# A change to a kernel

A Trainium2 kernel in Tile. Each change is traced through the code before it is run; then its result is given, and at the end why.

## The inputs

From the reference program:

~~~python
D_MODEL = 1024
BATCH = 1
SEQ = 512
DEPTH = 2
N_MIXERS = 2
EXPAND = 2
D_INNER = EXPAND * D_MODEL
M_HEADS = 4
M_HEAD_DIM = D_INNER // M_HEADS
CONV_WIDTH = 4
G_HEADS = 4
G_KEY_DIM = D_INNER // 2
G_KEY_HEAD = G_KEY_DIM // G_HEADS
G_VAL_HEAD = D_INNER // G_HEADS
G_GATE_RANK = 16
G_GATE_TAU = 16.0
G_IN_WIDTH = 2 * G_KEY_DIM + 2 * D_INNER + G_GATE_RANK
CHUNK = 64
NORM_EPS = 1e-6
N_MLSTM_LAYERS = (DEPTH + 1) // 2
N_GLA_LAYERS = DEPTH // 2
kernel_name = 'hybrid_mlstm_gla_sandwich'
_drawn_inputs = setup_inputs
def setup_inputs(seed: int = 0) -> dict:
    key = jax.random.key(seed)
    ks = jax.random.split(key, 24)
    nA, nB, E, D = N_MLSTM_LAYERS, N_GLA_LAYERS, D_INNER, D_MODEL
    def nrm(k, shape, scale=1.0):
        return jax.random.normal(k, shape, jnp.float32) * scale
    f_bias = jnp.linspace(3.0, 6.0, M_HEADS, dtype=jnp.float32)[None, :] + nrm(ks[10], (nA, M_HEADS), 0.1)
    i_bias = nrm(ks[11], (nA, M_HEADS), 0.1)
    return {
        'x': nrm(ks[0], (BATCH, SEQ, D)),
        'pre_norm_w': 1.0 + nrm(ks[1], (DEPTH, D), 0.02),
        'post_norm_w': 1.0 + nrm(ks[2], (DEPTH, D), 0.02),
        'm_w_in': nrm(ks[3], (nA, D, 2 * E), D ** -0.5),
        'm_conv_w': nrm(ks[4], (nA, CONV_WIDTH, E), CONV_WIDTH ** -0.5),
        'm_conv_b': nrm(ks[5], (nA, E), 0.02),
        'm_wq': nrm(ks[6], (nA, M_HEADS, M_HEAD_DIM, M_HEAD_DIM), M_HEAD_DIM ** -0.5),
        'm_wk': nrm(ks[7], (nA, M_HEADS, M_HEAD_DIM, M_HEAD_DIM), M_HEAD_DIM ** -0.5),
        'm_wv': nrm(ks[8], (nA, M_HEADS, M_HEAD_DIM, M_HEAD_DIM), M_HEAD_DIM ** -0.5),
        'm_w_gate': nrm(ks[9], (nA, 3 * E, 2 * M_HEADS), 0.1 * (3 * E) ** -0.5),
        'm_b_gate': jnp.concatenate([i_bias, f_bias], axis=-1),
        'm_norm_w': 1.0 + nrm(ks[12], (nA, E), 0.02),
        'm_skip': 1.0 + nrm(ks[13], (nA, E), 0.02),
        'm_w_out': nrm(ks[14], (nA, E, D), E ** -0.5),
        'g_w_in': nrm(ks[15], (nB, D, G_IN_WIDTH), D ** -0.5),
        'g_w_gate_up': nrm(ks[16], (nB, G_GATE_RANK, G_KEY_DIM), G_GATE_RANK ** -0.5),
        'g_b_gate': nrm(ks[17], (nB, G_KEY_DIM), 0.1),
        'g_norm_w': 1.0 + nrm(ks[18], (nB, E), 0.02),
        'g_w_out': nrm(ks[19], (nB, E, D), E ** -0.5),
    }
def setup_inputs(seed=0):
    import zlib
    import numpy as np
    out = dict(_drawn_inputs(seed))
    spreads = {}
    factors = {}
    for name, (base, spread) in spreads.items():
        noise = np.random.default_rng([zlib.crc32(name.encode()), seed]).standard_normal(out[name].shape)
        drawn = base * np.exp(spread * noise) if base else spread * noise
        out[name] = __import__('jax').numpy.asarray(drawn.astype(out[name].dtype))
    for name, factor in factors.items():
        out[name] = (out[name] * factor).astype(out[name].dtype)
    return out
~~~

## The kernel

This version passes the check below.

~~~python
from contextlib import ExitStack
import numpy as np
import concourse.bass as bass
import concourse.tile as tile
from concourse import mybir
from concourse._compat import with_exitstack
F32 = mybir.dt.float32
F32R = mybir.dt.float32r
I32 = mybir.dt.int32
AF = mybir.ActivationFunctionType
ALU = mybir.AluOpType
AX = mybir.AxisListType
P = 128
T = 512
D = 1024
E = 2048
KD = D // P
KE = E // P
NH = 4
HT = 4
EPS = 1e-6
NEG = -1.0e30
OFF = [0, 512, 896, 1152]
WID = [512, 384, 256, 128]
SW = 1280
PV_PRE = 0
PV_POST = 16
PV_CW = 32
PV_CB = 96
PV_MNW = 112
PV_SKIP = 128
PV_GB = 144
PV_GNW = 152
PV_BI = 168
PV_BF = 169
NPV = 170
MAX_HALF = 32.0
NT2 = 63
LA = 2
def exact_scores(nc, A, G, qraw, kraw, sq, masks, tmps, pss, mm, lvl_masks):
    for i in range(2):
        nc.sync.dma_start(masks[i], lvl_masks[i])
    e, sc = tmps
    for h in range(NH):
        nc.vector.memset(A[h], 0.0)
        for lv, half in enumerate([256, 128, 64, 32, 16, 8, 4, 2, 1, 0]):
            for i in range(2):
                g, q, k = (z[2 * h + i] for z in (G, qraw, kraw))
                if half == 0:
                    nc.vector.tensor_copy(sq[i], q)
                    nc.vector.tensor_copy(sq[2 + i], k)
                    continue
                gb = g.rearrange("p (b t) -> p b t", t=2 * half)
                nc.vector.tensor_sub(e.rearrange("p (b t) -> p b t", t=2 * half), gb,
                                     gb[:, :, half - 1:half].broadcast_to(list(gb.shape)))
                nc.scalar.activation(e, e, AF.Abs)
                nc.scalar.activation(e, e, AF.Exp, scale=-1.0 / 16)
                nc.vector.tensor_mul(sq[i], q, e)
                nc.vector.tensor_mul(sq[2 + i], k, e)
            if half >= P:
                for sb in range(4):
                    s0 = sb * P
                    if s0 % (2 * half) >= half:
                        continue
                    t0 = s0 - s0 % (2 * half) + half
                    ps = pss[sb % 2]
                    for i in range(2):
                        mm(ps[:, 0:half], sq[2 + i][:, s0:s0 + P], sq[i][:, t0:t0 + half], i == 0, i == 1)
                    a0 = OFF[sb] + t0 - s0
                    nc.scalar.mul(A[h][:, a0:a0 + half], ps[:, 0:half], 1.0 / 16)
                continue
            m = masks[(lv - 2) // 4][:, (lv - 2) % 4 * P:((lv - 2) % 4 + 1) * P]
            for sb in range(4):
                ps = pss[sb % 2]
                sl = slice(sb * P, (sb + 1) * P)
                for i in range(2):
                    mm(ps[:, 0:P], sq[2 + i][:, sl], sq[i][:, sl], i == 0, i == 1)
                nc.scalar.mul(sc[:, sl], ps[:, 0:P], 1.0 / 16)
                nc.vector.copy_predicated(A[h][:, OFF[sb]:OFF[sb] + P], m, sc[:, sl])
@with_exitstack
def tile_mlstm_gla(ctx, tc, xT, pvec, cst, wg, wgv, w_min, w_qk, w_v, w_mout,
                   w_gqk, w_gr, w_gu, w_gv, w_gz, w_gout, lvl_masks, outT):
    nc = tc.nc
    cp = ctx.enter_context(tc.tile_pool(name="cp", bufs=1))
    wp = ctx.enter_context(tc.tile_pool(name="wp", bufs=3))
    tp = ctx.enter_context(tc.tile_pool(name="tp", bufs=1))
    dp = ctx.enter_context(tc.tile_pool(name="dp", bufs=1, space=bass.MemoryType.DRAM))
    pp = ctx.enter_context(tc.tile_pool(name="pp", bufs=1, space=bass.MemoryType.PSUM))
    ctx.enter_context(tc.manual_schedule(engines={mybir.EngineType.PE, mybir.EngineType.Activation,
                                                  mybir.EngineType.DVE}))
    def t2(name, dt=F32):
        return tp.tile([P, T], dt, tag="t2", bufs=NT2, name=name)
    def t2s(name, n, dt=F32):
        return [t2(f"{name}{i}", dt) for i in range(n)]
    def t5(name, dt=F32):
        return tp.tile([P, SW], dt, tag="t5", bufs=7, name=name)
    def psum(name):
        return pp.tile([P, T], F32, tag="ps", bufs=8, name=name)
    def mm(out, lhsT, rhs, start, stop):
        nc.tensor.matmul(out, lhsT=lhsT, rhs=rhs, start=start, stop=stop)
    HALF = [slice(0, T // 2), slice(T // 2, T)]
    FULL = slice(0, T)
    table = [None]
    def use(name):
        if table[0] != name:
            nc.scalar.preload_act_table_set(name)
            table[0] = name
    LNEXP, SILU = "natural_log_exp_and_others", "silu_and_others"
    def split(hi, lo, src):
        nc.scalar.copy(hi, src)
        nc.vector.tensor_sub(lo, src, hi.bitcast(F32))
    jobs, laters, steps, spare = [], [], [], []
    def job(fn, *srcs, n=1, b=0, la=LA):
        jobs.append((fn, srcs, n, b, la))
    def later(k, fn):
        laters.append([k, fn])
    def load_raw(src):
        raw = wp.tile([P, 1024], F32, tag="raw", name="raw")
        nc.sync.dma_start(raw, src)
        return raw
    def split_chunk(raw, kind):
        if kind == "ring":
            hi = wp.tile([P, 1024], F32R, tag="whi", name="whi")
            lo = wp.tile([P, 1024], F32R, tag="wlo", name="wlo")
        elif kind == "keep":
            hi, lo = t5("khi", F32R)[:, 0:1024], t5("klo", F32R)[:, 0:1024]
        else:
            hi, lo = t2s("khi", 2, F32R), t2s("klo", 2, F32R)
            for i in range(2):
                split(hi[i], lo[i], raw[:, i * T:(i + 1) * T])
            return hi, lo
        split(hi, lo, raw)
        return [hi[:, 0:T], hi[:, T:]], [lo[:, 0:T], lo[:, T:]]
    def part(w, off, n):
        return w[off // T][:, off % T:off % T + n]
    def run_jobs():
        srcs = [x for j in jobs for x in j[1]]
        raws, ready, used = [], [], 0
        for fn, ss, n, b, la in jobs:
            used += len(ss)
            while len(ready) < min(used + la, len(srcs)):
                while len(raws) < min(len(ready) + 3, len(srcs)):
                    raws.append(load_raw(srcs[len(raws)][0]))
                i = len(ready)
                ready.append(split_chunk(raws[i], srcs[i][1]))
            due = [x for x in laters if x[0] <= 1]
            for x in laters:
                x[0] -= 1
            for x in due:
                laters.remove(x)
                x[1]()
            for _ in range(n):
                if steps:
                    steps.pop(0)()
            for _ in range(b):
                if spare:
                    spare.pop(0)()
            fn(*ready[used - len(ss):used])
        assert not steps and not laters and not spare
        jobs.clear()
    ring = lambda ap: (ap, "ring")
    keep = lambda ap: (ap, "keep")
    use(SILU)
    xt = t2s("x", KD)
    pv = cp.tile([P, NPV], F32, name="pv")
    nc.scalar.dma_start(pv, pvec)
    def col(i, rows=P):
        return pv[0:rows, i:i + 1]
    raw0 = [wp.tile([P, 1024], F32, tag="raw", name="raw") for _ in range(2)]
    cs = cp.tile([P, 4 * P + 20], F32, name="cs")
    def load_half(i, j):
        sl = slice(j * T, (j + 1) * T)
        nc.sync.dma_start(raw0[i][:, sl], w_min[i][:, sl])
    for k in range(KD):
        nc.sync.dma_start(xt[k], xT[k * P:(k + 1) * P])
        if k < 2:
            load_half(k, 0)
        elif k == 3:
            load_half(0, 1)
            load_half(1, 1)
    nc.sync.dma_start(cs, cst)
    ident = cs[:, 0:P]
    ones_f = cs[:, P:2 * P]
    selg = cs[:, 3 * P:4 * P]
    csr = cp.tile([P, 3 * P + 20], F32R, name="csr")
    ident_r = csr[:, 0:P]
    ones_r = csr[:, P:2 * P]
    mneg_r = csr[:, 2 * P:3 * P]
    sel_r = csr[:, 3 * P:3 * P + 20]
    epst = cp.tile([P, 1], F32, name="epst")
    nc.vector.memset(epst, EPS)
    tiny = cp.tile([P, 1], F32, name="tiny")
    nc.vector.memset(tiny, 1e-37)
    warm = t2("warm", F32R)
    nc.vector.memset(warm.bitcast(F32), 0.0)
    wps = psum("warm")
    for _ in range(9):
        mm(wps, warm[:, 0:P], warm, True, True)
    def rstd_of(acc, n, sl=FULL):
        ps = psum("ssq")[:, sl]
        mm(ps, ones_f, acc[:, sl], True, True)
        rs = t2("rs")
        use(LNEXP)
        nc.scalar.activation(rs[:, sl], ps, AF.Ln, bias=epst, scale=1.0 / n)
        nc.scalar.activation(rs[:, sl], rs[:, sl], AF.Exp, scale=-0.5)
        return rs
    def add_square(acc, src, sl=FULL, eng=nc.vector):
        sq = t2("sq")
        nc.scalar.square(sq[:, sl], src)
        if acc is None:
            return sq
        eng.tensor_add(acc[:, sl], acc[:, sl], sq[:, sl])
        return acc
    def proj(ps, chunk, rhi, rlo, start=True, stop=True, sl=FULL):
        whi, wlo = chunk
        n = len(rhi)
        for k in range(n):
            wh, wl = part(whi, k * P, P), part(wlo, k * P, P)
            mm(ps, wh, rhi[k][:, sl], start and k == 0, False)
            mm(ps, wh, rlo[k][:, sl], False, False)
            mm(ps, wl, rhi[k][:, sl], False, stop and k == n - 1)
    def natural(pss, chunk, base, lhi, llo, total):
        whi, wlo = chunk
        for kk in range(2):
            k = base + kk
            wh, wl = whi[kk], wlo[kk]
            for st in range(4):
                tb = slice(st * P, (st + 1) * P)
                mm(pss[st], lhi[k][:, tb], wh, k == 0, False)
                mm(pss[st], lhi[k][:, tb], wl, False, False)
                mm(pss[st], llo[k][:, tb], wh, False, k == total - 1)
    ghi, glo = t2s("ghi", KD, F32R), t2s("glo", KD, F32R)
    first = []
    fps = [psum(f"u0{i}") for i in range(2)]
    def first_mm(i, k):
        (whi, wlo), ps = first[i], fps[i]
        wh, wl = part(whi, k * P, P), part(wlo, k * P, P)
        mm(ps, wh, ghi[k], k == 0, False)
        mm(ps, wh, glo[k], False, False)
        mm(ps, wl, ghi[k], False, k == KD - 1)
    def split_half(raw, hl, i):
        sl = slice(i * T, (i + 1) * T)
        split(hl[0][:, sl], hl[1][:, sl], raw[:, sl])
    wfirst = [[wp.tile([P, 1024], F32R, tag=t, name=t) for t in ("whi", "wlo")] for _ in range(2)]
    first = [[[w[:, 0:T], w[:, T:]] for w in hl] for hl in wfirst]
    for k in range(KD):
        nc.scalar.activation(ghi[k], xt[k], AF.Identity, scale=col(PV_PRE + k))
        nc.vector.scalar_tensor_tensor(glo[k], xt[k], col(PV_PRE + k), ghi[k].bitcast(F32),
                                       op0=ALU.mult, op1=ALU.subtract)
        if k < 2:
            split_half(raw0[k], wfirst[k], 0)
        elif k == 3:
            for i in range(2):
                split_half(raw0[i], wfirst[i], 1)
        first_mm(0, k)
        if k:
            for kk in ((0, 1) if k == 1 else (k,)):
                first_mm(1, kk)
    nc.vector.tensor_copy(csr[:, 0:3 * P], cs[:, 0:3 * P])
    nc.vector.tensor_copy(csr[:, 3 * P:], cs[:, 4 * P:])
    wgs = t2("wgs")[:, 0:256].rearrange("p (a b) -> p a b", b=8)
    wgr = t2("wgr", F32R).rearrange("p (a b) -> p a b", b=16)
    nc.scalar.dma_start(wgs, wg)
    hhi, hlo = t2s("hhi", KD, F32R), t2s("hlo", KD, F32R)
    uc_d = dp.tile([KE, P, T], F32, name="uc_d")
    gacc = psum("gacc")
    gcount = [0]
    def gate_add(w, hi, lo):
        for r in (hi, lo):
            mm(gacc[0:16, :], w, r, gcount[0] == 0, False)
            gcount[0] += 1
    vg = cp.tile([P, NH, 4, 8], F32, name="vg")
    vmean = cp.tile([P, 4 * NH], F32, name="vmean")
    def v_gate_load(h, g):
        st["wv", h, g] = t2("wv")
        nc.sync.dma_start(st["wv", h, g], wgv[h, g:g + 1, :].broadcast_to([P, T]))
    def v_gate(h, g, i):
        j, w, o = t2("vp"), st["wv", h, g], vg[:, h, i, g:g + 1]
        if (g + i) % 2 and (h < NH - 1 or g < 4):
            nc.gpsimd.tensor_mul(j, V[h][i], w)
            later(2, lambda: nc.scalar.activation(j, j, AF.Copy, accum_out=o))
        else:
            nc.vector.scalar_tensor_tensor(j, V[h][i], 1.0, w, op0=ALU.mult, op1=ALU.mult, accum_out=o)
        if i == 3 and g + 4 < 8:
            v_gate_load(h, g + 4)
    def v_gates(h):
        for g in range(4):
            v_gate_load(h, g)
        spare.extend([lambda g=g, i=i: v_gate(h, g, i) for g in range(8) for i in range(4)])
    def v_gates_end():
        for h in range(1, NH):
            nc.vector.tensor_add(vg[:, 0], vg[:, 0], vg[:, h])
        for i in range(4):
            mm(gacc[0:8, i * P:(i + 1) * P], vg[:, 0, i, :], ident, False, i == 3)
    A = [None] * NH
    V = [None] * NH
    st = {}
    uh, ul, ch, cl, q, kq = ({} for _ in range(6))
    def u_split(n, src):
        uh[n], ul[n] = t2("uhi", F32R), t2("ulo", F32R)
        split(uh[n], ul[n], src)
    def u_conv(n, src):
        c = t2("conv")
        nc.scalar.activation(c, src, AF.Identity, bias=col(PV_CB + n), scale=col(PV_CW + 48 + n))
        for j in range(1, 4):
            nc.vector.scalar_tensor_tensor(c[:, j:], src[:, 0:T - j], col(PV_CW + 16 * (3 - j) + n),
                                           c[:, j:], op0=ALU.mult, op1=ALU.add)
        def act():
            uc = t2("uc")
            use(SILU)
            nc.scalar.activation(uc, c, AF.Silu)
            ch[n], cl[n] = t2("chi", F32R), t2("clo", F32R)
            split(ch[n], cl[n], uc)
            us = t2("us")
            nc.scalar.mul(us, uc, col(PV_SKIP + n))
            nc.sync.dma_start(uc_d[n], us)
        later(1, act)
    def u_scaled(ns, pss):
        us = t2s("u32", len(ns))
        for u, ps in zip(us, pss):
            nc.vector.tensor_mul(u, ps, st["rsx"])
        for n, u in zip(ns, us):
            u_split(n, u)
        steps.extend([lambda n=n, u=u: u_conv(n, u) for n, u in zip(ns, us)])
    def h_step(ks):
        hs = t2s("hf", len(ks))
        for k, hf in zip(ks, hs):
            nc.vector.scalar_tensor_tensor(hf, xt[k], col(PV_PRE + k), st["rsx"], op0=ALU.mult, op1=ALU.mult)
        for k, hf in zip(ks, hs):
            split(hhi[k], hlo[k], hf)
    def u_job(n):
        def run(chunk):
            ps = psum("u")
            if n < 4:
                proj(ps, chunk, ghi, glo)
                fps.append(ps)
            else:
                proj(ps, chunk, hhi, hlo)
                u_split(n, ps)
                u_conv(n, ps)
            if n == 2:
                acc = None
                for k in range(KD):
                    acc = add_square(acc, xt[k])
                st["accx"] = acc
            if n == 3:
                st["rsx"] = rstd_of(st["accx"], D)
                u_scaled(range(4), fps)
                steps.extend([lambda k=k: h_step((k, k + 1)) for k in range(0, KD, 2)])
        job(run, ring(w_min[n]), b=3)
    def v_evac(h, pss):
        V[h] = t2s(f"V{h}", 4)
        for i in range(4):
            nc.scalar.activation(V[h][i], pss[i], AF.Copy, accum_out=vmean[:, 4 * h + i:4 * h + i + 1])
        c = vmean[:, 4 * h:4 * h + 4]
        nc.vector.tensor_scalar_mul(c, c, -1.0 / T)
        v_gates(h)
    def v_job(h, c):
        def run(chunk):
            if c == 0:
                st["v"] = [psum("v") for _ in range(4)]
            pss = st["v"]
            natural(pss, chunk, 2 * c, [uh[4 * h + i] for i in range(4)], [ul[4 * h + i] for i in range(4)], 4)
            if c == 1:
                later(2 if h else 1, lambda: v_evac(h, pss))
        job(run, ring(w_v[2 * h + c]), n=1, b=4)
    def qk_job(h, which, c):
        d = (q, kq)[which]
        def run(chunk):
            whi, wlo = chunk
            for e in range(2):
                n = 4 * h + 2 * c + e
                ps = psum("qk")
                for k in range(4):
                    wh, wl = part(whi, k * 256 + e * P, P), part(wlo, k * 256 + e * P, P)
                    mm(ps, wh, ch[4 * h + k], k == 0, False)
                    mm(ps, wh, cl[4 * h + k], False, False)
                    mm(ps, wl, ch[4 * h + k], False, k == 3)
                d[n] = t2("qkh", F32R), t2("qkl", F32R)
                split(*d[n], ps)
            def gates():
                for e in range(2):
                    n = 4 * h + 2 * c + e
                    gate_add(wgr[:, 16 * which + n, :], *d[n])
            later(2 if h else 3, gates)
        job(run, ring(w_qk[which, 2 * h + c]), n=1, b=(1, 4, 4, 6)[h])
    def score(h):
        A[h] = t5(f"A{h}")
        for sb in range(4):
            ps = psum("sc")
            ts = slice(sb * P, T)
            sl = slice(sb * P, (sb + 1) * P)
            o = ps[:, 0:WID[sb]]
            for i in range(4):
                n = 4 * h + i
                mm(o, kq[n][0][:, sl], q[n][0][:, ts], i == 0, False)
                mm(o, kq[n][0][:, sl], q[n][1][:, ts], False, False)
                mm(o, kq[n][1][:, sl], q[n][0][:, ts], False, i == 3)
            nc.scalar.mul(A[h][:, OFF[sb]:OFF[sb] + WID[sb]], o, float(T) ** -0.5)
    zs = [None] * KE
    znext = [0]
    raw_z = []
    def z_job(n=1, b=0, early=False):
        i = znext[0]
        znext[0] += 1
        def run(chunk):
            ps = psum("z")
            proj(ps, chunk, *((ghi, glo) if early else (hhi, hlo)))
            def evac():
                zs[i] = t2(f"z{i}")
                if early:
                    nc.vector.tensor_mul(zs[i], ps, st["rsx"])
                else:
                    nc.scalar.copy(zs[i], ps)
                raw_z.append(i)
            later(1, evac)
        job(run, ring(w_min[16 + i]), n=n, b=b)
    def silu_z():
        use(SILU)
        for i in raw_z:
            nc.scalar.activation(zs[i], zs[i], AF.Silu)
        raw_z.clear()
    nc.scalar.copy(wgr[:, :, 0:8], wgs)
    nc.vector.tensor_sub(wgr[:, :, 8:16], wgs, wgr[:, :, 0:8].bitcast(F32))
    for h in range(NH):
        for i in range(4):
            if 4 * h + i >= 2:
                u_job(4 * h + i)
        if h == 0:
            for _ in range(2):
                z_job(n=2, early=True)
        for c in range(2):
            v_job(h, c)
        if h:
            job(lambda h=h: score(h - 1), b=8)
        for which in range(2):
            for c in range(2):
                qk_job(h, which, c)
    R16 = 16
    br = tp.tile([P, T], F32R, tag="br", name="br")
    ac = cp.tile([P, 4 * R16], F32, name="ac")
    g = {}
    def rows(name):
        g[name] = t2(name)[0:R16, :]
        return g[name]
    def gates1():
        v_gates_end()
        nc.vector.memset(br.bitcast(F32), 0.0)
        nc.vector.memset(rows("zr"), 0.0)
        nc.scalar.copy(rows("gs"), gacc[0:16, :])
    def gates2():
        ips, fps = psum("ips"), psum("fps")
        mm(fps[0:R16, :], selg[0:16, 16:32], g["gs"], True, True)
        mm(ips[0:R16, :], selg[0:16, 0:16], g["gs"], True, True)
        gi, ab, lf = rows("gi"), rows("ab"), rows("lf")
        nc.scalar.activation(ab, fps[0:R16, :], AF.Abs, bias=col(PV_BF, R16))
        nc.vector.tensor_scalar(lf, fps[0:R16, :], scalar1=col(PV_BF, R16), scalar2=0.0,
                                op0=ALU.add, op1=ALU.min)
        use(LNEXP)
        nc.scalar.activation(ab, ab, AF.Exp, scale=-1.0)
        nc.scalar.activation(ab, ab, AF.Ln, bias=1.0)
        nc.scalar.activation(gi, ips[0:R16, :], AF.Identity, bias=col(PV_BI, R16))
        nc.vector.tensor_sub(lf, lf, ab)
        mrow, fm, gl, ar, bb = (rows(n) for n in ("mrow", "fm", "gl", "ar", "bb"))
        nc.vector.tensor_tensor(fm.rearrange("p (b t) -> p b t", t=P), lf.rearrange("p (b t) -> p b t", t=P),
                                selg[0:R16, 32:36].unsqueeze(2).broadcast_to([R16, 4, P]), op=ALU.mult)
        nc.vector.tensor_tensor_scan(gl, fm, g["zr"], 0.0, op0=ALU.add, op1=ALU.add)
        nc.vector.tensor_sub(ar, gi, gl)
        nc.vector.tensor_tensor_scan(mrow, lf, gi, 0.0, op0=ALU.add, op1=ALU.max)
        nc.vector.tensor_scalar_max(mrow, mrow, 0.0)
        nc.vector.tensor_sub(bb, gl, mrow)
    def gates3():
        nc.scalar.copy(br[0:16, :], g["bb"])
        nc.scalar.copy(br[64:80, :], g["mrow"])
        nc.vector.tensor_sub(br[32:48, :], g["bb"], br[0:16, :].bitcast(F32))
        nc.vector.tensor_sub(br[96:112, :], g["mrow"], br[64:80, :].bitcast(F32))
        aps = psum("aps")
        for sb in range(4):
            nc.tensor.transpose(aps[:, sb * R16:(sb + 1) * R16], g["ar"][:, sb * P:(sb + 1) * P],
                                ident[0:R16, 0:R16])
        nc.vector.tensor_copy(ac, aps[:, 0:4 * R16])
    yhi, ylo = [None] * KE, [None] * KE
    S, VS, EM = {}, {}, {}
    def split_scores(h):
        S[h] = t5("shi", F32R), t5("slo", F32R)
        split(*S[h], A[h])
    W = {}
    def decay(h):
        use(LNEXP)
        W[h] = t5("w")
        for sb in range(4):
            ps = psum("dm")
            j = 4 * h + sb
            n = WID[sb]
            mm(ps[:, 0:n], sel_r[0:112, j:j + 1].broadcast_to([112, P]), br[0:112, sb * P:T], True, False)
            mm(ps[:, 0:P], ident_r, mneg_r, False, True)
            nc.scalar.activation(W[h][:, OFF[sb]:OFF[sb] + n], ps[:, 0:n], AF.Exp,
                                 bias=ac[:, sb * R16 + j:sb * R16 + j + 1])
        mps = psum("mps")
        mm(mps, sel_r[0:112, 16 + h:17 + h].broadcast_to([112, P]), br[0:112, :], True, True)
        EM[h] = t2("em")
        nc.scalar.activation(EM[h], mps, AF.Exp, scale=-1.0)
    def weigh(h):
        nc.vector.tensor_mul(A[h], A[h], W[h])
    def split_v(h):
        VS[h] = t2s("vhi", 4, F32R), t2s("vlo", 4, F32R)
        for i in range(4):
            hi, lo = VS[h][0][i], VS[h][1][i]
            vm = vmean[:, 4 * h + i:4 * h + i + 1]
            nc.scalar.activation(hi, V[h][i], AF.Identity, bias=vm)
            nc.vector.scalar_tensor_tensor(lo, V[h][i], vm, hi.bitcast(F32), op0=ALU.add, op1=ALU.subtract)
    def attend(ps, h, vt):
        vs = slice(vt * P, (vt + 1) * P)
        (shi, slo), (vhi, vlo) = S[h], VS[h]
        for sb in range(4):
            o = ps[:, sb * P:T]
            sl = slice(OFF[sb], OFF[sb] + WID[sb])
            mm(o, vhi[sb][:, vs], shi[:, sl], sb == 0, False)
            mm(o, vhi[sb][:, vs], slo[:, sl], False, False)
            mm(o, vlo[sb][:, vs], shi[:, sl], False, sb == 3)
    HC, ACC, E2, NUM = {}, {}, {}, {}
    def m_num(h):
        den = psum("den")
        shi, slo = S[h]
        for sb in range(4):
            sl = slice(OFF[sb], OFF[sb] + WID[sb])
            mm(den[:, sb * P:T], ones_r, shi[:, sl], sb == 0, False)
            mm(den[:, sb * P:T], ones_r, slo[:, sl], False, sb == 3)
        ad = t2("ad")
        nc.scalar.activation(ad, den, AF.Abs)
        nc.vector.tensor_max(ad, ad, EM[h])
        if steps:
            steps.pop(0)()
        NUM[h] = [psum("num") for _ in range(4)]
        sqs = []
        for vt in range(4):
            attend(NUM[h][vt], h, vt)
            sqs.append(t2("sq"))
            nc.scalar.square(sqs[vt], NUM[h][vt])
            if vt:
                nc.gpsimd.tensor_add(sqs[0], sqs[0], sqs[vt])
        ACC[h] = sqs[0]
        E2[h] = t2("e2")
        nc.scalar.activation(E2[h], ad, AF.Square, scale=EPS ** 0.5)
    def m_scale(h):
        HC[h] = t2s("hc", 4)
        for vt in range(4):
            n = 4 * h + vt
            nc.vector.scalar_tensor_tensor(HC[h][vt], NUM[h][vt], col(PV_MNW + n), zs[n], op0=ALU.mult, op1=ALU.mult)
    def load_uc(n):
        st["uc", n] = t2("ucr")
        nc.sync.dma_start(st["uc", n], uc_d[n])
    def m_skip(h):
        for vt in range(4):
            n = 4 * h + vt
            if vt < 2:
                load_uc(n + 2)
            nc.gpsimd.tensor_mul(zs[n], st["uc", n], zs[n])
    def m_rstd(h):
        ps = psum("ssq")
        mm(ps, ones_f, ACC[h], True, True)
        rs = t2("rs")
        use(LNEXP)
        nc.vector.scalar_tensor_tensor(rs, ps, 1.0 / T, E2[h], op0=ALU.mult, op1=ALU.add)
        nc.scalar.activation(rs, rs, AF.Ln, bias=tiny)
        nc.scalar.activation(rs, rs, AF.Exp, scale=-0.5)
        st["rs", h] = rs
    def g_rstd(h):
        st["rs", h] = rstd_of(ACC[h], T)
    def m_y(h, vts):
        for vt in vts:
            nc.vector.tensor_mul(HC[h][vt], HC[h][vt], st["rs", h])
        for vt in vts:
            nc.vector.tensor_add(HC[h][vt], HC[h][vt], zs[4 * h + vt])
    def y_split(h, vts):
        for vt in vts:
            n = 4 * h + vt
            yhi[n], ylo[n] = t2(f"yhi{n}", F32R), t2(f"ylo{n}", F32R)
            split(yhi[n], ylo[n], HC[h][vt])
    z_job(b=8)
    job(lambda: score(NH - 1))
    job(gates1)
    job(silu_z, n=0)
    z_job()
    job(silu_z, n=0)
    job(gates2)
    z_job()
    z_job()
    job(gates3)
    z_job()
    job(lambda: (decay(0), weigh(0), split_scores(0), split_v(0)))
    job(lambda: (load_uc(0), load_uc(1)), n=0)
    z_job()
    job(lambda: (decay(1), steps.extend([lambda: None, lambda: (weigh(1), split_scores(1))])))
    def head_steps(h):
        m_rstd(h)
        if h + 2 < NH:
            decay(h + 2)
        m_y(h, (0, 1))
        if h + 1 == NH:
            m_y(h, (2, 3))
            y_split(h, range(4))
        else:
            steps.extend([lambda: (split_v(h + 1), m_y(h, (2, 3)), silu_z(), load_uc(4 * h + 4), load_uc(4 * h + 5)),
                          lambda: None,
                          lambda: y_split(h, range(4))])
            if h + 2 < NH:
                steps.append(lambda: (weigh(h + 2), split_scores(h + 2)))
    OUT = {}
    NF = 3
    def out_full(layer, n, mid=None):
        def run(chunk):
            for half in range(2):
                OUT["ps", n, half] = psum("op")[:, HALF[half]]
                proj(OUT["ps", n, half], chunk, yhi[0:8], ylo[0:8], True, False, HALF[half])
                if mid and half == 0:
                    mid()
        job(run, ring((w_mout, w_gout)[layer][2 * n]))
    def out_job(layer, n, c, half, after=None):
        sl = HALF[half]
        def run(chunk):
            r = slice(8 * c, 8 * c + 8)
            if c == 0:
                OUT["ps", n, half] = psum("op")[:, sl]
            ps = OUT["ps", n, half]
            assert c == 0 or all(yhi[r])
            proj(ps, chunk, yhi[r], ylo[r], c == 0, c == 1, sl)
            if c == 1:
                if n == 0 and half == 0:
                    OUT["o"] = t2s("o", KD)
                OUT["acc", half] = add_square(OUT["acc", half] if n else None, ps, sl)
                nc.scalar.mul(OUT["o"][n][:, sl], ps, col(PV_POST + KD * layer + n))
            if after:
                after()
        job(run, ring((w_mout, w_gout)[layer][2 * n + c]))
    def residual(layer, half, src, done):
        sl = HALF[half]
        xr = {}
        def load(k):
            if k < KD:
                xr[k] = t2("xr")[:, sl]
                nc.sync.dma_start(xr[k], src(k)[:, sl])
        def rstd():
            OUT["rs", half] = rstd_of(OUT["acc", half], D, sl)
            load(0)
            load(1)
        def add(k):
            o = OUT["o"]
            if k < KD:
                nc.vector.tensor_mul(o[k][:, sl], o[k][:, sl], OUT["rs", half][:, sl])
            if k > 1:
                done(k - 2, o[k - 2][:, sl], sl)
            if 1 <= k <= KD:
                nc.vector.tensor_add(o[k - 1][:, sl], o[k - 1][:, sl], xr[k - 1])
                load(k + 1)
        return rstd, add
    def out_stage(layer, early, after_half, done=0, ahead=0):
        for n in range(done, NF):
            out_full(layer, n, early if n == done and not layer else None)
            if n == done and layer:
                job(early, n=0)
        for n in range(NF, NF + ahead):
            out_job(layer, n, 0, 0)
        for half in range(2):
            for n in range(KD):
                if n >= NF + ahead * (half == 0):
                    out_job(layer, n, 0, half)
                out_job(layer, n, 1, half, after_half if (n, half) == (0, 1) else None)
    for h in range(NH):
        job(lambda h=h: (m_num(h), m_scale(h), m_skip(h)), n=0)
        if h < NH - 1:
            z_job()
            job(lambda h=h: head_steps(h), n=0)
            for i in range((2, 3, 0)[h]):
                z_job(n=i < 2)
            if h == 2:
                for n in range(2):
                    out_full(0, n)
    x1_d = dp.tile([KD, P, T], F32, name="x1_d")
    ghi2, glo2 = [None] * KD, [None] * KD
    x_rows = lambda k: xT[k * P:(k + 1) * P]
    acc2 = {}
    def x1_done(k, x1, sl):
        if ghi2[k] is None:
            ghi2[k], glo2[k] = t2(f"g2h{k}", F32R), t2(f"g2l{k}", F32R)
        nc.scalar.activation(ghi2[k][:, sl], x1, AF.Identity, scale=col(PV_PRE + 8 + k))
        nc.vector.scalar_tensor_tensor(glo2[k][:, sl], x1, col(PV_PRE + 8 + k),
                                       ghi2[k][:, sl].bitcast(F32), op0=ALU.mult, op1=ALU.subtract)
        acc2[sl.start] = add_square(acc2.get(sl.start), x1, sl, nc.gpsimd)
        nc.sync.dma_start(x1_d[k][:, sl], x1)
    def after_half0():
        rstd, add = residual(0, 0, x_rows, x1_done)
        steps.append(rstd)
        steps.extend([lambda k=k: add(k) for k in range(KD + 2)])
    rstdB, addB = residual(0, 1, x_rows, x1_done)
    out_stage(0, lambda: (head_steps(NH - 1), steps.extend([lambda: None] * 4 + [lambda i=i: gla_weights(i // 2, i % 2) for i in range(4)])),
              after_half0, 2, 2)
    wrst, guw = [None] * 2, [None] * 2
    def gla_weights(i, part):
        if i + part == 0:
            wgrr = st["wgrr"] = t2("wgrr")[:, 0:128].rearrange("p (a b) -> p a b", b=16)
            nc.sync.dma_start(wgrr, w_gr)
            st["wg5"] = t5("wrst", F32R), t5("guw", F32R)
        wr, gw = st["wg5"]
        if part:
            gur = st["gur"]
            guw[i] = gw[:, T * i:T * (i + 1)]
            nc.scalar.copy(guw[i][0:96], gur[0:96])
            nc.vector.tensor_sub(guw[i][64:96], gur[64:96], guw[i][64:96].bitcast(F32))
            return
        wrst[i] = wr[:, 384 * i:384 * (i + 1)].rearrange("p (k a b c) -> p k a b c", k=4, a=3, b=2)
        gur = st["gur"] = t2("gur")
        for g6 in range(6):
            nc.sync.dma_start(gur[16 * g6:16 * (g6 + 1), :], w_gu[:, i * T:(i + 1) * T])
        for g3 in range(3):
            ws, wd = st["wgrr"][:, 4 * i:4 * i + 4, :], wrst[i]
            nc.scalar.copy(wd[:, :, g3, 0, :], ws)
            nc.vector.tensor_sub(wd[:, :, g3, 1, :], ws, wd[:, :, g3, 0, :].bitcast(F32))
    rst = tp.tile([96, T], F32R, tag="br", name="rst")
    rs1 = cp.tile([P, T], F32, name="rs1")
    rcol = cp.tile([P, 4], F32, name="rcol")
    def low_rank(half):
        sl = HALF[half]
        ps = psum("rps")[0:96, sl]
        for k in range(KD):
            lw = wrst[k // 4][:, k % 4].rearrange("p a b c -> p (a b c)")
            mm(ps, lw, ghi2[k][:, sl], k == 0, False)
            mm(ps, lw, glo2[k][:, sl], False, k == KD - 1)
        st["rps", half] = ps
    def low_rank_evac(half):
        sl = HALF[half]
        r = t2("r")[0:96, sl]
        nc.vector.tensor_mul(r, st["rps", half], rs1[0:96, sl])
        nc.scalar.copy(rst[:, sl], r)
        nc.vector.tensor_sub(rst[32:64, sl], r[32:64], rst[32:64, sl].bitcast(F32))
    def pre_rstd(half):
        sl = HALF[half]
        ps = psum("ssq")[:, sl]
        mm(ps, ones_f, acc2[sl.start][:, sl], True, True)
        use(LNEXP)
        nc.scalar.activation(rs1[:, sl], ps, AF.Ln, bias=epst, scale=1.0 / D)
        nc.scalar.activation(rs1[:, sl], rs1[:, sl], AF.Exp, scale=-0.5)
    def rstd_columns():
        ps = psum("rc")
        for i in range(4):
            nc.tensor.transpose(ps[:, i * P:(i + 1) * P], rs1[:, i * P:(i + 1) * P], ident)
        nc.vector.tensor_copy(rcol, ps.rearrange("p (a b) -> p a b", b=P)[:, :, 0])
    G = [None] * 8
    nref = cp.tile([P, 8], F32, name="nref")
    psc, nsc, pbi, nbi = (cp.tile([P, 8], F32, name=f"gx{i}") for i in range(4))
    def gate_up(j):
        ps = psum("gu")
        mm(ps, guw[j // 4][0:96, j % 4 * P:(j % 4 + 1) * P], rst, True, True)
        ax, mn = t2("ax"), t2("mn")
        nc.scalar.activation(ax, ps, AF.Abs, bias=col(PV_GB + j))
        nc.vector.tensor_scalar(mn, ps, scalar1=col(PV_GB + j), scalar2=0.0, op0=ALU.add, op1=ALU.min)
        use(LNEXP)
        nc.scalar.activation(ax, ax, AF.Exp, scale=-1.0)
        nc.scalar.activation(ax, ax, AF.Ln, bias=1.0)
        G[j] = t2(f"G{j}")
        gg = G[j]
        nc.vector.tensor_tensor_scan(gg, mn, ax, 0.0, op0=ALU.add, op1=ALU.subtract)
        c = slice(j, j + 1)
        nc.vector.tensor_scalar_mul(nref[:, c], gg[:, T - 1:T], -1.0 / 32.0)
        nc.vector.tensor_scalar(psc[:, c], nref[:, c], scalar1=MAX_HALF, scalar2=1.0 / 16.0,
                                op0=ALU.is_le, op1=ALU.mult)
        nc.vector.tensor_scalar_mul(nsc[:, c], psc[:, c], -1.0)
        nc.vector.tensor_scalar(pbi[:, c], psc[:, c], scalar1=nref[:, c], scalar2=16.0,
                                op0=ALU.mult, op1=ALU.mult)
        nc.vector.tensor_scalar_mul(nbi[:, c], pbi[:, c], -1.0)
    qraw, kraw = [None] * 8, [None] * 8
    sqk = [None] * 2
    def gqk(which, j, chunk, sl=FULL):
        raw = (qraw, kraw)[which]
        if raw[j] is None:
            raw[j] = t2("qkraw")
        ps = psum("gqk")[:, sl]
        proj(ps, chunk, ghi2, glo2, True, True, sl)
        return lambda: nc.vector.tensor_mul(raw[j][:, sl], ps, rs1[:, sl])
    def gscale(which, j):
        e = t2("e")
        use(LNEXP)
        if which == 0:
            nc.scalar.activation(e, G[j], AF.Exp, scale=psc[:, j:j + 1], bias=pbi[:, j:j + 1])
        else:
            nc.scalar.activation(e, G[j], AF.Exp, scale=nsc[:, j:j + 1], bias=nbi[:, j:j + 1])
        if j < 4 and sqk[j // 2] is None:
            sqk[j // 2] = t2s(f"sqk{j // 2}", 4)
        nc.vector.tensor_mul(sqk[j // 2 % 2][2 * which + j % 2], (qraw, kraw)[which][j], e)
    def gscore(h):
        sq = sqk[h % 2]
        A[h] = t5(f"GA{h}")
        for sb in range(4):
            ps = psum("gsc")
            o = ps[:, 0:WID[sb]]
            for i in range(2):
                mm(o, sq[2 + i][:, sb * P:(sb + 1) * P], sq[i][:, sb * P:T], i == 0, i == 1)
            nc.scalar.mul(A[h][:, OFF[sb]:OFF[sb] + WID[sb]], o, 1.0 / 16)
            d = A[h][:, OFF[sb]:OFF[sb] + P]
            nc.gpsimd.affine_select(d, d, pattern=[[1, P]], compare_op=ALU.is_ge, fill=0.0, base=0,
                                    channel_multiplier=-1)
    kept = {}
    def kept_a(w, j, kind, la=LA):
        def run(chunk):
            kept[w, j] = chunk
            later(1, gqk(w, j, chunk, HALF[0]))
        job(run, (w_gqk[w, j], kind), n=2, la=la)
    def kept_b(w, j):
        job(lambda: later(2, gqk(w, j, kept[w, j], HALF[1])))
    head = [(0, 0), (1, 0), (0, 1), (1, 1), (0, 2)]
    job(lambda: pre_rstd(0), n=0)
    kept_a(*head[0], "keep")
    job(lambda: (rstdB(), steps.extend([lambda k=k: addB(k) for k in range(KD + 2)])), n=0)
    kept_a(*head[1], "keep")
    kept_a(*head[2], "keep2")
    job(lambda: low_rank(0), n=2)
    kept_a(*head[3], "keep2", 1)
    kept_a(*head[4], "keep2", 0)
    job(lambda: low_rank_evac(0), n=8, la=0)
    job(lambda: low_rank(1), la=0)
    kept_b(*head[0])
    job(lambda: pre_rstd(1))
    job(lambda: low_rank_evac(1))
    kept_b(*head[1])
    kept_b(*head[2])
    job(lambda: gate_up(0))
    kept_b(*head[3])
    job(lambda: gate_up(1))
    kept_b(*head[4])
    job(rstd_columns)
    def full_qk(w, j, after):
        def run(chunk):
            ev = gqk(w, j, chunk)
            later(1, lambda: (ev(), after and after()))
        job(run, ring(w_gqk[w, j]))
    rest = [(w, j) for h in range(NH) for w, j in ((0, 2 * h), (1, 2 * h), (0, 2 * h + 1), (1, 2 * h + 1))
            if (w, j) not in head]
    todo = [lambda: gate_up(2), lambda: (gscale(0, 0), gscale(1, 0)), lambda: gate_up(3),
            lambda: (gscale(0, 1), gscale(1, 1))]
    for j in range(2, 8):
        if j + 2 < 8:
            todo.append(lambda j=j: gate_up(j + 2))
        if j % 2 == 0:
            todo.append(lambda j=j: gscore(j // 2 - 1))
        if j < 7:
            todo.append(lambda j=j: (gscale(0, j), gscale(1, j)))
    for i, (w, j) in enumerate(rest):
        a, b = len(todo) * i // len(rest), len(todo) * (i + 1) // len(rest)
        full_qk(w, j, lambda fs=todo[a:b]: [f() for f in fs])
    def gv_job(h, c):
        def run(chunk):
            if c == 0:
                st["gv", h] = [psum("gv") for _ in range(4)]
            pss = st["gv", h]
            natural(pss, chunk, 2 * c, ghi2, glo2, 8)
            if c == 3:
                def evac():
                    VS[h] = t2s("gvhi", 4, F32R), t2s("gvlo", 4, F32R)
                    for i in range(4):
                        hi, lo = VS[h][0][i], VS[h][1][i]
                        nc.scalar.activation(hi, pss[i], AF.Identity, scale=rcol[:, i:i + 1])
                        nc.vector.scalar_tensor_tensor(lo, pss[i], rcol[:, i:i + 1], hi.bitcast(F32),
                                                       op0=ALU.mult, op1=ALU.subtract)
                later(1, evac)
        job(run, ring(w_gv[h, c]))
    mx = cp.tile([P, 1], F32, name="mx")
    mx1 = cp.tile([1, 1], F32, name="mx1")
    wide = cp.tile([1, 1], I32, name="wide")
    def range_test():
        mxp = psum("mxp")
        nc.tensor.transpose(mxp[0:1, 0:P], mx, ident)
        nc.vector.reduce_max(mx1, mxp[0:1, 0:P], axis=AX.X)
        nc.vector.tensor_scalar(wide, mx1, scalar1=MAX_HALF, scalar2=None, op0=ALU.is_gt)
    def branch():
        pss = [psum("lv") for _ in range(2)]
        for ps in pss:
            nc.vector.memset(ps[:, 0:1], 0.0)
        flag = nc.values_load(wide[0:1, 0:1], min_val=0, max_val=1)
        with tc.If(flag):
            exact_scores(nc, A, G, qraw, kraw, sqk[0], [t.bitcast(I32) for t in sqk[1][0:2]], sqk[1][2:4],
                         pss, mm, lvl_masks)
        table[0] = None
    def g_att(h):
        pt = t2s("pt", 4)
        acc = None
        for vt in range(4):
            n = 4 * h + vt
            ps = psum("o")
            attend(ps, h, vt)
            nc.vector.scalar_tensor_tensor(pt[vt], ps, col(PV_GNW + n), zs[n], op0=ALU.mult, op1=ALU.mult)
            acc = add_square(acc, ps)
        HC[h], ACC[h] = pt, acc
    def g_y(h, vt):
        n = 4 * h + vt
        y = HC[h][vt]
        nc.vector.tensor_mul(y, y, st["rs", h])
        if vt:
            y_split(h, [vt - 1])
        if vt == 3:
            y_split(h, [3])
    def gz_job(n):
        def run(chunk):
            ps = psum("gz")
            proj(ps, chunk, ghi2, glo2)
            zs[n] = t2(f"gz{n}")
            nc.vector.tensor_mul(zs[n], ps, rs1)
            def act():
                use(SILU)
                nc.scalar.activation(zs[n], zs[n], AF.Silu)
            later(1, act)
        job(run, ring(w_gz[n]))
    job(lambda: nc.vector.reduce_max(mx, nref, axis=AX.X), n=0)
    gz_job(0)
    job(lambda: (range_test(), gscale(0, 7), gscale(1, 7)))
    gz_job(1)
    job(lambda: gscore(NH - 1))
    gz_job(2)
    job(branch)
    gz_job(3)
    for c in range(4):
        gv_job(0, c)
    job(lambda: split_scores(0))
    for h in range(NH):
        if h + 1 < NH:
            for c in range(4):
                gv_job(h + 1, c)
        job(lambda h=h: g_att(h))
        if h + 1 < NH:
            gz_job(4 * h + 4)
            job(lambda h=h: (g_rstd(h), split_scores(h + 1)), n=0)
            for i in range(1, 4):
                gz_job(4 * h + 4 + i)
                job(lambda h=h, i=i: (g_y(h, i - 1), g_y(h, 3) if i == 3 else None))
    def early1():
        g_rstd(NH - 1)
        steps.extend([lambda v=v: (g_y(NH - 1, v), g_y(NH - 1, v + 1)) for v in (0, 2)])
    def x_done(k, x, sl):
        nc.sync.dma_start(outT[k * P:(k + 1) * P, sl], x)
    x1_rows = lambda k: x1_d[k]
    def after_half1():
        rstd, add = residual(1, 0, x1_rows, x_done)
        steps.append(rstd)
        steps.extend([lambda k=k: add(k) for k in range(KD + 2)])
    out_stage(1, early1, after_half1)
    last_rstd, last_add = residual(1, 1, x1_rows, x_done)
    job(lambda: (last_rstd(), [last_add(k) for k in range(KD + 2)]), n=11)
    run_jobs()
def _host(inputs):
    a = {k: np.ascontiguousarray(np.asarray(v)) for k, v in inputs.items()}
    cc = np.ascontiguousarray
    out = {}
    out["xT"] = cc(a["x"].reshape(T, D).T)
    pm = lambda v: v.reshape(-1, P).T
    c1 = lambda v: np.concatenate([np.repeat(v, 4), np.zeros(P - 16, np.float32)])[:, None]
    bg = a["m_b_gate"].reshape(8)
    out["pvec"] = cc(np.concatenate([
        pm(a["pre_norm_w"]), pm(a["post_norm_w"]), pm(a["m_conv_w"]), pm(a["m_conv_b"]),
        pm(a["m_norm_w"]), pm(a["m_skip"]), pm(a["g_b_gate"]), pm(a["g_norm_w"]),
        c1(bg[:4]), c1(bg[4:])], axis=1))
    cst = np.zeros((P, 4 * P + 20), np.float32)
    cst[:, 0:P] = np.eye(P)
    cst[:, P:2 * P] = 1.0
    s, t = np.meshgrid(np.arange(P), np.arange(P), indexing="ij")
    cst[:, 2 * P:3 * P] = np.where(t < s, NEG, 0.0)
    for h in range(4):
        for sb in range(4):
            j = 4 * h + sb
            for base in (0, 8):
                cst[base + h, 3 * P + j] = 1.0
                cst[base + 4 + h, 3 * P + 16 + j] = 1.0
            cst[j, 3 * P + 32:3 * P + 36] = (np.arange(4) >= sb)
            cst[j, 4 * P + j] = 1.0
            cst[32 + j, 4 * P + j] = 1.0
        cst[64 + 4 * h, 4 * P + 16 + h] = 1.0
        cst[96 + 4 * h, 4 * P + 16 + h] = 1.0
    out["cst"] = cst
    mg = a["m_w_gate"].reshape(48, P, 8)
    out["wg"] = cc(mg[:32].transpose(1, 0, 2))
    out["wgv"] = cc(a["m_w_gate"].reshape(3, 4, 512, 8)[2].transpose(0, 2, 1))
    wv = a["m_wv"].reshape(4, 512, 512)
    colc = lambda w, kt, n: cc(w.reshape(kt, P, w.shape[1] // n, n).transpose(2, 1, 0, 3).reshape(-1, P, kt * n))
    rowc = lambda w: cc(w.reshape(w.shape[0] // 256, 2, P, w.shape[1]).transpose(0, 2, 1, 3).reshape(-1, P, 1024))
    out["w_min"] = colc(a["m_w_in"].reshape(D, 2 * E), 8, P)
    out["w_qk"] = np.stack([np.concatenate([colc(a[n].reshape(4, 512, 512)[h], 4, 256) for h in range(4)])
                            for n in ("m_wq", "m_wk")])
    out["w_v"] = np.concatenate([rowc(wv[h]) for h in range(4)])
    outc = lambda w: cc(w.reshape(2, 8, P, 8, P).transpose(3, 0, 2, 1, 4).reshape(16, P, 1024))
    out["w_mout"] = outc(a["m_w_out"].reshape(E, D))
    gw = a["g_w_in"].reshape(D, 6160)
    out["w_gqk"] = np.stack([colc(gw[:, 0:1024], 8, P), colc(gw[:, 1024:2048], 8, P)])
    out["w_gr"] = cc(gw[:, 6144:].reshape(8, P, 16).transpose(1, 0, 2))
    out["w_gu"] = cc(a["g_w_gate_up"].reshape(16, 1024))
    out["w_gv"] = np.stack([rowc(cc(gw[:, 2048 + 512 * h:2048 + 512 * (h + 1)])) for h in range(4)])
    out["w_gz"] = colc(gw[:, 4096:6144], 8, P)
    out["w_gout"] = outc(a["g_w_out"].reshape(E, D))
    lm = np.zeros((8, P, P), np.int32)
    for i, half in enumerate([64, 32, 16, 8, 4, 2, 1]):
        lm[i] = (s // (2 * half) == t // (2 * half)) & (s % (2 * half) < half) & (t % (2 * half) >= half)
    lm[7] = s == t
    out["lvl_masks"] = lm.reshape(2, 4, P, P).transpose(0, 2, 1, 3).reshape(2, P, 4 * P)
    return {k: cc(v) for k, v in out.items()}
_INS = ["xT", "pvec", "cst", "wg", "wgv", "w_min", "w_qk", "w_v", "w_mout",
        "w_gqk", "w_gr", "w_gu", "w_gv", "w_gz", "w_gout", "lvl_masks"]
def kernel(**inputs):
    import concourse.bacc as bacc
    from concourse.bass_utils import run_bass_kernel_spmd
    host = _host(inputs)
    nc = bacc.Bacc("TRN2", target_bir_lowering=False, num_devices=1)
    arrays, args = {}, []
    for name in _INS:
        arr = host[name]
        arrays[f"in_{name}"] = arr
        args.append(nc.dram_tensor(f"in_{name}", arr.shape, mybir.dt.from_np(arr.dtype), kind="ExternalInput").ap())
    args.append(nc.dram_tensor("out_dram", (D, T), F32, kind="ExternalOutput").ap())
    with tile.TileContext(nc) as tc:
        tile_mlstm_gla(tc, *args)
    r = run_bass_kernel_spmd(nc, [arrays], core_ids=[0])
    return np.ascontiguousarray(r.results[0]["out_dram"].T).reshape(1, T, D)
~~~

## The check

Each version is built for the chip and then run in the instruction-level simulator with its race detector on. The run must end, and the outputs must be finite and agree with the reference within bounds. A version can fail by a data race, a semaphore race, a deadlock, NaN or inf, wrong values, a read of memory that it has not written, or a refusal by the build. The simulator fills memory that was never written with NaN and refuses most reads of bytes that still belong to an earlier tile. Tile gives a tile its slot at its first write; tiles of one tag take their slots in the order in which the code first writes them, while other ready work may be reordered; a deadlock over slots is found when the kernel is built.

## Change 1, to the kernel above

~~~diff
--- before.py
+++ after.py
@@ -35,8 +35,8 @@
 PV_BF = 169
 NPV = 170
 MAX_HALF = 32.0
-NT2 = 63
-LA = 2
+NT2 = 57
+LA = 3
 def exact_scores(nc, A, G, qraw, kraw, sq, masks, tmps, pss, mm, lvl_masks):
     for i in range(2):
         nc.sync.dma_start(masks[i], lvl_masks[i])
@@ -120,8 +120,8 @@
         return raw
     def split_chunk(raw, kind):
         if kind == "ring":
-            hi = wp.tile([P, 1024], F32R, tag="whi", name="whi")
-            lo = wp.tile([P, 1024], F32R, tag="wlo", name="wlo")
+            hi = wp.tile([P, 1024], F32R, tag="whi", bufs=4, name="whi")
+            lo = wp.tile([P, 1024], F32R, tag="wlo", bufs=4, name="wlo")
         elif kind == "keep":
             hi, lo = t5("khi", F32R)[:, 0:1024], t5("klo", F32R)[:, 0:1024]
         else:
@@ -241,7 +241,7 @@
     def split_half(raw, hl, i):
         sl = slice(i * T, (i + 1) * T)
         split(hl[0][:, sl], hl[1][:, sl], raw[:, sl])
-    wfirst = [[wp.tile([P, 1024], F32R, tag=t, name=t) for t in ("whi", "wlo")] for _ in range(2)]
+    wfirst = [[wp.tile([P, 1024], F32R, tag=t, bufs=4, name=t) for t in ("whi", "wlo")] for _ in range(2)]
     first = [[[w[:, 0:T], w[:, T:]] for w in hl] for hl in wfirst]
     for k in range(KD):
         nc.scalar.activation(ghi[k], xt[k], AF.Identity, scale=col(PV_PRE + k))
@@ -343,6 +343,8 @@
                 for k in range(KD):
                     acc = add_square(acc, xt[k])
                 st["accx"] = acc
+                nc.scalar.copy(wgr[:, :, 0:8], wgs)
+                nc.vector.tensor_sub(wgr[:, :, 8:16], wgs, wgr[:, :, 0:8].bitcast(F32))
             if n == 3:
                 st["rsx"] = rstd_of(st["accx"], D)
                 u_scaled(range(4), fps)
@@ -420,8 +422,6 @@
         for i in raw_z:
             nc.scalar.activation(zs[i], zs[i], AF.Silu)
         raw_z.clear()
-    nc.scalar.copy(wgr[:, :, 0:8], wgs)
-    nc.vector.tensor_sub(wgr[:, :, 8:16], wgs, wgr[:, :, 0:8].bitcast(F32))
     for h in range(NH):
         for i in range(4):
             if 4 * h + i >= 2:
~~~

### Trace

1. Diff, in order.
   - `NT2` goes 63 → 57: slots of tag `t2`, each [P,512] fp32 = 2048 B per partition.
   - `LA` goes 2 → 3: run-ahead of the weight splits, also the default `la` of `kept_a`.
   - `split_chunk` ring: tags `whi` and `wlo` get `bufs=4` in place of the pool's 3.
   - `wfirst`: the same tags, the same `bufs=4`.
   - `u_job`, branch `n == 2`: gains the two instructions that build `wgr` from `wgs` (both `t2`).
   - The same two lines leave the code that ran before `run_jobs`.

2. Space. `t2` falls by 6·2048 = 12288 B. `whi` and `wlo` each gain 4096 B, together 8192 B. The net change is −4096 B per partition, so a kernel that fitted still fits. No PSUM tag changes.

3. Does the ring hold with `LA` 3? In `run_jobs`, `len(ready) < min(used + la, len(srcs))` prepares the current chunk plus three, four live tiles per tag against four slots. First trip: `wfirst` holds two slots, and u_job(2) splits chunks 0 to 3. Chunks 2 and 3 need the two `wfirst` slots, whose readers are the `first_mm` calls already issued on TensorE ahead of every job. Middle trip: chunk i+3 reuses the slot of chunk i−1, whose matmuls belong to the preceding source job. Last trip: `len(srcs)` caps it. `raw` allows three loads ahead of `ready`, and each slot's split precedes the next use. The ring closes.

4. Do the `keep` chunks, split earlier now, overflow the seven `t5` slots? `wg5` holds two (`wrst`, `guw`), and the two "keep" chunks hold four, which makes six. `S[3]` was last read in `m_num(3)`, before the remaining out jobs. That is at most seven.

5. Is `wgr` written before its first read? The first job is u_job(2), which now issues `nc.scalar.copy(wgr[:, :, 0:8], wgs)` and the `tensor_sub`. The first reader is `gate_add(wgr[:, 16 * which + n, :], ...)` inside `gates`, queued by qk_job(0) with `later(3, ...)`, many jobs after. `wgs` is filled by `nc.scalar.dma_start(wgs, wg)` before `run_jobs`. The operands and dtypes are the ones of the removed lines. Every byte is written in time.

6. Can `t2` run on 57 slots? Live tiles are counted in program order on ScalarE, VectorE and TensorE, which `manual_schedule` fixes. After head 0's qk jobs these must survive until later code:
   - `wgr`: 1, read by gates up to head 3.
   - `hhi`, `hlo`: 16, read by all later u and z jobs.
   - `zs[0]`, `zs[1]`: 2, read in `m_scale(0)`.
   - `V[0]`: 4, read by `v_gate` and `split_v(0)`.
   - `q`, `kq` of head 0: 4·2 + 4·2 = 16, read in `score(0)`, whose job stands after head 1's u and v jobs.

   The sum is 39.

7. Gate tiles. `v_evac(0)` runs at head 0's first qk job and queues 32 gates with four `wv` tiles loaded. The qk jobs pop one each (gates 0–3), then the u jobs pop three each: u4 takes 4–6, u5 takes 7–9, u6 takes 10–12. Each g with i = 3 loads g+4, so after gate 11 the live `wv` are g = 3, 4, 5, 6, which is 4. Gates with (g+i) odd hold `vp` for two jobs through `later(2, ...)`. In u5 that is gate 9 (g2,i1). In u6 they are gate 11 (g2,i3) and gate 12 (g3,i0).

8. The end of u6: 39 + 4 `wv` + 6 (`uh`, `ul` of n = 4, 5, 6) + 4 (`ch`, `cl` of 4, 5) + 1 (`conv` of 6) + 3 pending `vp` (9, 11, 12) = 57. All slots are in use.

9. Job u7 starts with its due laters: gate 9's activation (−1 → 56), then `act` of n = 6. `uc` is written by Silu from `c`: 57. `c` is then free: 56. `split(ch[n], cl[n], uc)` writes `ch`: 57, then `nc.vector.tensor_sub(lo, src, hi.bitcast(F32))` first writes `cl` while `uc` and `ch` are still read: 58. Directly: 39+4+6+4+2 = 55, plus `uc`, `ch`, `cl` = 58.

10. Could some holder release without passing this point? `uh`/`ul` wait for v_job(1,·) matmuls, whose own program places come after u7. `ch`/`cl` wait for head 1's qk jobs. `q`/`kq` wait for `score(0)`. The two `vp` wait for ScalarE activations placed one job later, behind `nc.scalar.mul(us, uc, ...)`, which itself needs a new slot `us` queued after `cl`. `wv` 3 to 6 wait for gates 13 onward, behind this same subtraction on VectorE or later in slot order. Nothing releases, so the subtraction never gets a slot.

11. Does the count agree with the passing 63? One job later, at v_job(1,0): gate 14 is the one pending `vp`, so 39 + 4 + 8 + 6 + 1 = 58 beside `conv` of 7 before `act` of n = 7; with `ch`, `cl`, `uc`, `us`, and `c` then free, it is 62, which fits in 63. On 57 the base alone is already too large. The smaller pool therefore misses by five there, so an off-by-one in step 9 would not save it.

12. The count does not depend on the ring change or on the moved `wgr` lines: `wgs` is gone by then and `wgr` is live in both versions. The cycle is in the fixed order of the compute engines and is met on every schedule, when the kernel is built. The forecast is a slot deadlock on tag `t2`; no fault was found in the other hunks.

Verdict before the run: it deadlocks (chance of passing: 3 in 100).

### Result

The version deadlocked.

~~~text
DeadlockException: Deadlock detected!
Tile us_2157 (needed by I-2158, InstActivation from kernel.py::315) is waiting for a slot of tag 't2' of pool 'tp' (bufs=57); all of that tag's slots are held by V00_596, V01_597, V02_598, V03_599, V10_1206, V11_1207, V12_1208, V13_1209, V20_1808, V21_1809, V22_1810, V23_1811, chi_2097, chi_2153, clo_2098, clo_2154, hhi0_214, hhi1_215, hhi2_216, hhi3_217, hhi4_218, hhi5_219, hhi6_220, hhi7_221, hlo0_222, hlo1_223, hlo2_224, hlo3_225, hlo4_226, hlo5_227, hlo6_228, hlo7_229, qkh_1848, qkh_1865, qkh_1898, qkh_1915, qkh_1954, qkh_1971, qkh_2010, qkh_2027, qkl_1849, qkl_1866, qkl_1899, qkl_1916, qk [cut]
Tile raw_2257 (needed by I-2258, InstDMACopy from kernel.py::119) is waiting for a slot of tag 'raw' (without tag= or offset=, a tile's tag is its name) of pool 'wp' (bufs=3); all of that tag's slots are held by raw_2083, raw_2144, raw_2200.
If the tiles on a line above must be live at the same time, raise bufs= for their tag or give some of them another tag.
  line 1015, in kernel: with tile.TileContext(nc) as tc:
~~~

## Trying a fix

The tag is as forecast, the place is not: step 10 misses that TensorE runs `v_job` matmuls ahead and frees `uh`/`ul`. `us_2157` belongs to `act` of n = 13, at u14's start in head 3. Recounted, the full 57 are `V` 12, `hhi`/`hlo` 16, `q`/`kq` 16, `chi`/`clo` 4, `uc`, `wgr`, two `zs`, likely three `wv` and two `vp` (gates 19, 20); the list is cut after the first `qk` names. ScalarE needs `us` before their activations, one job later. `NT2 = 57` set this off; the `raw_2257` line likely follows from it. n = 15 would need 60, and head 3's second qk job 61. Freeing each `vp` one job sooner cuts both to 58; 59 slots hold that, while 60 would exceed the old space total.

~~~diff
--- before.py
+++ after.py
@@ -36,5 +36,5 @@
 NPV = 170
 MAX_HALF = 32.0
-NT2 = 57
+NT2 = 59
 LA = 3
 def exact_scores(nc, A, G, qraw, kraw, sq, masks, tmps, pss, mm, lvl_masks):
@@ -279,5 +279,5 @@
         if (g + i) % 2 and (h < NH - 1 or g < 4):
             nc.gpsimd.tensor_mul(j, V[h][i], w)
-            later(2, lambda: nc.scalar.activation(j, j, AF.Copy, accum_out=o))
+            later(1, lambda: nc.scalar.activation(j, j, AF.Copy, accum_out=o))
         else:
             nc.vector.scalar_tensor_tensor(j, V[h][i], 1.0, w, op0=ALU.mult, op1=ALU.mult, accum_out=o)
~~~

With `later(1, ...)` the pending `vp` retire before `act` allocates: n = 13 needs 56, n = 14 57, n = 15 58, and the second qk job of head 3 58, against 59. Two extra slots add 4096 B, exactly the saving left by the change, so space equals the first version's. The operands keep their tracked dependencies. The remaining risk is a later peak, chiefly `x1_done` beside 32 `yhi`/`ylo` tiles, counted near 55 with `LA` 3. Chance of passing: 77 in 100.

The patched version passed the check.

The run confirms that 59 slots and the earlier activation together pass; neither hunk was tested alone, and the patched version was not run on a chip. The patch cures the shortage for the check: slots are added and `vp` holds one for less time. It gives up two of the six slots cut, and one job of slack between Pool's multiply and ScalarE's activation. By the tries' counts the margin is one slot.

## Why change 1 failed

The deciding rule comes from the check and the message: a tile needs its slot at its first write, and a build in which no holder of the tag can release one is refused. An engine in fixed order that waits for a slot also holds back the releases placed behind it. Before the change the larger pool protected these lines: with 63 slots the version passed, so no engine waited for a slot that could never be released.

On a chip. The build stops while the instructions are being ordered, so no program exists and nothing reaches a chip.

The trace in hindsight. The tag was right, the place wrong. Step 6 pointed the right way, by listing tiles that outlive a head.

Steps 9 and 10 are false: "the subtraction never gets a slot". The message shows `V10`–`V23` written, so head 1 was passed and the blocked tile is `us`, not `cl`. At least one of the 58 counted was not held. The message does not show which, but by the code `uh`/`ul` of n = 4 and 5 are candidates: v_job(1,0) reads only those, and step 10 took its later place in the program for a wait on ScalarE and VectorE. Step 8's "All slots are in use" rests on the same program-order count, which TensorE running ahead need not bear out.

Step 11 is false: "misses by five there". That point was passed on 57 slots. By then all of head 1's `uh`/`ul` are written and the v chunks are split ahead, so TensorE can likely run the v jobs and release them while ScalarE waits.

Step 12 puts the cycle there too. Steps 3 and 5, on the ring and on `wgr`, are not contradicted, and the patched version passed with both hunks in place.

To carry over. When a change cuts the slots of a shared tag, count the live tiles at every likely peak, the last head included, where tiles kept from every earlier head (here `V`) have piled up. Order holds per engine only, so another engine running ahead may release slots that a program-order count keeps.
